# A change to a kernel

A Trainium2 kernel in Tile. Each change is traced through the code before it is run; then its result is given, and at the end why.

## The inputs

From the reference program:

~~~python
D_MODEL = 1024
BATCH = 1
SEQ = 512
DEPTH = 2
GRID_W = 64
CTX_LEN = 256
D_MIX = D_MODEL
N_MIXERS = 4
GROUP_W = D_MIX // N_MIXERS
N_PARTS = 10
D_IN = N_PARTS * GROUP_W
CONV_A_K = 31
DIFF_HEADS = 4
DIFF_DQK = GROUP_W // (2 * DIFF_HEADS)
DIFF_DV = 2 * DIFF_DQK
ROPE_HALF = DIFF_DQK // 2
ROPE_BASE = 10000.0
Q_BLOCK = 128
CHUNK = 128
SG_GROUPS = 4
SG_DIM = GROUP_W // SG_GROUPS
CONV_D_K = 3
D_FF = 4 * D_MODEL
EPS = 1e-6
kernel_name = 'hybrid_parallel_group_dit_block'
_drawn_inputs = setup_inputs
def setup_inputs(seed: int = 0) -> dict:
    key = jax.random.key(seed)
    ks = jax.random.split(key, 32)
    def nrm(k, shape, scale):
        return jax.random.normal(k, shape, jnp.float32) * scale
    def gain(k, shape):
        return 1.0 + nrm(k, shape, 0.05)
    return {
        'x': nrm(ks[0], (BATCH, SEQ, D_MODEL), 1.0),
        'c': nrm(ks[1], (BATCH, D_MODEL), 1.0),
        'ctx': nrm(ks[2], (BATCH, CTX_LEN, D_MODEL), 1.0),
        'c_ctx': nrm(ks[3], (D_MODEL,), 1.0),
        'ada_w': nrm(ks[4], (DEPTH, D_MODEL, 6 * D_MODEL), 0.5 * D_MODEL ** -0.5),
        'ada_b': nrm(ks[5], (DEPTH, 6 * D_MODEL), 0.01),
        'norm1_g': gain(ks[6], (DEPTH, D_MODEL)),
        'norm2_g': gain(ks[7], (DEPTH, D_MODEL)),
        'w_in': nrm(ks[8], (DEPTH, D_MODEL, D_IN), D_MODEL ** -0.5),
        'conv_a_w': nrm(ks[9], (DEPTH, CONV_A_K, GROUP_W), CONV_A_K ** -0.5),
        'conv_a_b': nrm(ks[10], (DEPTH, GROUP_W), 0.01),
        'ln_a_g': gain(ks[11], (DEPTH, GROUP_W)),
        'ln_a_b': nrm(ks[12], (DEPTH, GROUP_W), 0.01),
        'lam_q1': nrm(ks[13], (DEPTH, DIFF_DQK), 0.1),
        'lam_k1': nrm(ks[14], (DEPTH, DIFF_DQK), 0.1),
        'lam_q2': nrm(ks[15], (DEPTH, DIFF_DQK), 0.1),
        'lam_k2': nrm(ks[16], (DEPTH, DIFF_DQK), 0.1),
        'subln_g': gain(ks[17], (DEPTH, DIFF_DV)),
        'sg_ln_g': gain(ks[18], (DEPTH, GROUP_W)),
        'sg_ln_b': nrm(ks[19], (DEPTH, GROUP_W), 0.01),
        'sg_w': nrm(ks[20], (DEPTH, SG_GROUPS, CHUNK, CHUNK), CHUNK ** -0.5),
        'sg_b': gain(ks[21], (DEPTH, SG_GROUPS, CHUNK)),
        'conv_d_w': nrm(ks[22], (DEPTH, CONV_D_K, GROUP_W), CONV_D_K ** -0.5),
        'w_out': nrm(ks[23], (DEPTH, D_MIX, D_MODEL), D_MIX ** -0.5),
        'mlp_w1': nrm(ks[24], (DEPTH, D_MODEL, D_FF), D_MODEL ** -0.5),
        'mlp_w2': nrm(ks[25], (DEPTH, D_FF, D_MODEL), D_FF ** -0.5),
        'final_g': gain(ks[26], (D_MODEL,)),
    }
def setup_inputs(seed=0):
    import zlib
    import numpy as np
    out = dict(_drawn_inputs(seed))
    spreads = {}
    factors = {'conv_a_b': 8.0,
     'ln_a_g': 7.343,
     'ln_a_b': 64.0,
     'lam_q1': 8.0,
     'lam_k1': 27.147,
     'lam_q2': 8.0,
     'lam_k2': 8.0,
     'subln_g': 7.619,
     'sg_ln_g': 8.0,
     'sg_ln_b': 64.0,
     'sg_b': 7.574,
     'norm2_g': 3.571}
    for name, (base, spread) in spreads.items():
        noise = np.random.default_rng([zlib.crc32(name.encode()), seed]).standard_normal(out[name].shape)
        drawn = base * np.exp(spread * noise) if base else spread * noise
        out[name] = __import__('jax').numpy.asarray(drawn.astype(out[name].dtype))
    for name, factor in factors.items():
        out[name] = (out[name] * factor).astype(out[name].dtype)
    return out
~~~

## The kernel

This version passes the check below. Parts that the changes do not touch are left out, as marked.

~~~python
import heapq
import math
from contextlib import ExitStack
import concourse.bass as bass
import concourse.tile as tile
from concourse import mybir
from concourse._compat import with_exitstack
F32 = mybir.dt.float32
F32R = mybir.dt.float32r
BF16 = mybir.dt.bfloat16
AF = mybir.ActivationFunctionType
ALU = mybir.AluOpType
AX = mybir.AxisListType
PSUM = bass.MemoryType.PSUM
D = 1024
NL = 512
NC = 256
NT = NL + NC
DEPTH = 2
EPS = 1e-6
NBUF = 45
NPAD = 5
PADW = 15 + NL + 15 + NC + 15
RESERVE = 2
POOL_TAPS = 12
N_ATT = 12
ADA_GAP = (6000.0, 6000.0, 6000.0)
X_PAD = 3
N_MORE = 4
SPILL = (4, 5, 6)
SAVE_GAP = 4000.0
POOL_K = (1, 3, 5, 7)
RES_MOD = 2
SLACK = 0.0
CTX_LAG = 1
START = (0, "x", 4, 5, 1, "w", "c", 6, 7, 2, 8, 9, 3, 10, 11)
ROW0 = ("vp", "vv", "vp", "vv", "vp", "vv", "vp", "vv")
N_WT = 3
N_RAW, N_ARAW = 2, 3
S_G1, S_G2, S_CAW, S_CAB, S_LAG, S_LAB, S_CDW, S_SUB, S_ADAB = 0, 8, 16, 78, 80, 82, 84, 90, 91
N_SMALL = 91 + 48
GELU_C = 0.044715
GELU_S = math.sqrt(2.0 / math.pi)
SQ_D = 32.0 ** -0.5
K_OUT = [0, 1, 4, 5, 6, 7, 2, 3]
PRIO = {
    "weight_split": 1, "pe_main": 50, "ada_row": 45, "ada_rest": 45,
    "conv_dve": 30, "conv_pool": 30, "conv_norm": 20,
    "ev_aval": 10, "ev_agate": 10, "ev_cg": 10, "ev_xin": 10, "ev_bg": 3, "ev_u": 12, "ev_sv": 12, "ev_v": 8, "ev_qk": 8,
    "attention": 9, "attn_sub": 9, "attn_unit": 8, "attn_pv": 7, "attn_norm": 6,
    "residual": 10, "residual_ap": 14, "split_y": 2, "norm_third": 4, "norm_split": 3, "on_pool": 3, "affine": 3,
    "ev_ff": 10, "two": 14, "final_norm": 3, "group": 1, "ada_start": 2, "ada_turn": 1, "startup": 20, "cond_bcast": 7,
}
HAM_NS, HAM_COLS = 10240 / 3, 3060
class Ev:
    def __init__(self):
        self.t = None
        self.waiting = []
class Plan:
    def __init__(self):
        self.now = 0.0
        self.heap = []
        self.seq = 0
        self.prio = {}
        self.cols = {}
        self.current = 0
        self.asked = {e: [] for e in ("pe", "dve", "act", "pool")}
        self.taken = {e: False for e in self.asked}
        self.serving = {e: False for e in self.asked}
        self.taken["dma"] = False
        self.clock = {"pe": 0.0, "dve": 0.0, "act": 0.0, "pool": 0.0, "dma": 1700.0}
    def spawn(self, gen, at=None, prio=None):
        if gen not in self.prio:
            self.prio[gen] = PRIO.get(gen.__name__, self.current) if prio is None else prio
        self.seq += 1
        heapq.heappush(self.heap, (self.now if at is None else at, self.seq, gen))
    def op(self, eng, ns, lat=70.0):
        t = max(self.now, self.clock[eng]) + ns
        self.clock[eng] = t
        self.taken[eng] = False
        return t + lat
    def pe(self, cols, ns):
        w = int(max(self.now, self.clock["pe"]) / HAM_NS)
        if self.cols.get(w - 1, 0) < HAM_COLS:
            ns *= 2
        self.cols[w] = self.cols.get(w, 0) + cols
        return self.op("pe", ns, 150)
    def turn(self, eng):
        q = self.asked[eng]
        if not q and not self.taken[eng] and self.clock[eng] <= self.now:
            self.taken[eng] = True
            return
        ev = Ev()
        self.seq += 1
        heapq.heappush(q, (self.current, self.seq, ev))
        if not self.serving[eng]:
            self.serving[eng] = True
            self.spawn(self.serve(eng), prio=0)
        yield ev
    def serve(self, eng):
        while self.asked[eng]:
            if self.clock[eng] > self.now:
                yield self.clock[eng]
                continue
            if not self.taken[eng]:
                self.taken[eng] = True
                self.fire(heapq.heappop(self.asked[eng])[2])
            yield self.now
        self.serving[eng] = False
    def fire(self, ev, t=None):
        ev.t = self.now if t is None else max(t, self.now)
        for g in ev.waiting:
            self.spawn(g, ev.t)
        ev.waiting = []
    def run(self):
        while self.heap:
            t, _, g = heapq.heappop(self.heap)
            self.now = max(self.now, t)
            self.current = self.prio[g]
            try:
# ... lines 121 to 125 left out
            if isinstance(r, Ev):
                if r.t is None:
                    r.waiting.append(g)
                else:
                    self.spawn(g, max(r.t, self.now))
            else:
                self.spawn(g, max(r, self.now))
class Res:
    def __init__(self, plan, n, reserve=0, name=""):
        self.plan, self.free, self.reserve, self.name = plan, n, reserve, name
        self.queue = []
    def get(self, n=1, long=False):
        ev = Ev()
        self.queue.append((n, long, ev))
        self.serve()
        return ev
    def serve(self):
        rest = []
        for n, long, ev in self.queue:
            if self.free - n >= (self.reserve if long is True else int(long)):
                self.free -= n
                self.plan.fire(ev)
            else:
                rest.append((n, long, ev))
        self.queue = rest
    def put(self, n=1, at=None):
        def g():
            yield self.plan.now if at is None else at
            self.free += n
            self.serve()
        self.plan.spawn(g())
@with_exitstack
def hybrid_dit_kernel(
# ... lines 159 to 161 left out
    ctxT: bass.AP,
    ccol: bass.AP,
    ada0: bass.AP,
    adaT: bass.AP,
    small: bass.AP,
    fing: bass.AP,
    sgc: bass.AP,
    lamp: bass.AP,
    rope: bass.AP,
    ident: bass.AP,
    w_in: bass.AP,
    wo1: bass.AP,
# ... lines 174 to 177 left out
):
    nc = tc.nc
    P = Plan()
    const = ctx.enter_context(tc.tile_pool(name="const", bufs=1))
    ring = ctx.enter_context(tc.tile_pool(name="ring", bufs=3))
    pool = ctx.enter_context(tc.tile_pool(name="pool", bufs=NBUF))
    tiny = ctx.enter_context(tc.tile_pool(name="tiny", bufs=3))
    psp = ctx.enter_context(tc.tile_pool(name="psp", bufs=2, space=PSUM))
    ps1 = ctx.enter_context(tc.tile_pool(name="ps1", bufs=1, space=PSUM))
# ... lines 187 to 192 left out
    r_ring = Res(P, 3, name="ring")
    r_acc = Res(P, 2, name="acc")
    r_s = Res(P, 2, name="s")
    r_T = Res(P, 1, name="T")
    r_pv = Res(P, 1, name="pv")
    def buf(shape, dt=F32, name="buf"):
        return pool.tile(shape, dt, tag="u", name=name)
    def pad(name, dt=F32):
        return pool.tile([128, PADW], dt, tag="pad", bufs=NPAD, name=name)
    def bits(ap):
        return ap.bitcast(F32)
    def width(ap):
        n = 1
        for d in ap.shape[1:]:
            n *= d
        return n
    def v_tt(out, in0, in1, op):
        yield from P.turn("dve")
        nc.vector.tensor_tensor(out=out, in0=in0, in1=in1, op=op)
        return P.op("dve", 68 + 1.042 * width(out))
    def v_stt(out, in0, s, in1, op0, op1):
        yield from P.turn("dve")
        nc.vector.scalar_tensor_tensor(out=out, in0=in0, scalar=s, in1=in1, op0=op0, op1=op1)
        return P.op("dve", 130 + 1.042 * width(out))
    def v_ts(out, in0, s1, s2, op0, op1=None, psum=False):
        yield from P.turn("dve")
        if op1 is None:
            nc.vector.tensor_scalar(out=out, in0=in0, scalar1=s1, scalar2=None, op0=op0)
        else:
            nc.vector.tensor_scalar(out=out, in0=in0, scalar1=s1, scalar2=s2, op0=op0, op1=op1)
        return P.op("dve", 68 + (1.042 if psum else 0.52) * width(out))
    def v_copy(out, in_):
        yield from P.turn("dve")
        nc.vector.tensor_copy(out, in_)
        return P.op("dve", 68 + 0.52 * width(out))
    def act(out, in_, func, bias=None, scale=1.0, accum=None):
        kw = {}
        ptr = 0
        if bias is not None:
            kw["bias"] = bias
            ptr += 1
        if not isinstance(scale, float):
            ptr += 1
        if accum is not None:
            kw["accum_out"] = accum
            ptr += 1
        yield from P.turn("act")
        nc.scalar.activation(out=out, in_=in_, func=func, scale=scale, **kw)
        return P.op("act", 70 + 0.834 * width(out) + 70 * ptr)
    def a_copy(out, in_):
        yield from P.turn("act")
        nc.scalar.copy(out, in_)
        return P.op("act", (95 if width(out) > 600 else 55) + 0.834 * width(out))
    def p_tt(out, in0, in1, op):
        yield from P.turn("pool")
        nc.gpsimd.tensor_tensor(out=out, in0=in0, in1=in1, op=op)
        return P.op("pool", 100 + 2.16 * width(out) if op != ALU.pow else 300 + 165 * width(out))
    def p_ts(out, in0, s1, s2, op0, op1):
        yield from P.turn("pool")
        nc.gpsimd.tensor_scalar(out=out, in0=in0, scalar1=s1, scalar2=s2, op0=op0, op1=op1)
        return P.op("pool", 100 + 1.1 * width(out))
    def mm(out, lhsT, rhs, start, stop, ns=None):
        yield from P.turn("pe")
        nc.tensor.matmul(out, lhsT, rhs, start=start, stop=stop)
        n = width(out)
        passes = 1 if lhsT.dtype == F32R else 4
        return P.pe(n * passes, ns or max(n, 120) * passes / 2.4 + 2.5)
    def dma(out, in_, eng=None):
        (eng or nc.sync).dma_start(out=out, in_=in_)
        return P.op("dma", max(width(out) * 1.43, 60), 2300)
    id_sb = const.tile([128, 128], F32, name="id_sb")
    few = const.tile([128, 9], F32, name="few")
    ones, halves, mhalf, mean_w = few[:, 0:2], few[:, 2:4], few[:, 4:8], few[:, 8:9]
    fin_sb = const.tile([128, 8], F32, name="fin_sb")
    sc = const.tile([128, 8, 2], F32, name="sc")
    cbt = [const.tile([128, D], F32, name=f"cbt{s}") for s in range(2)]
    sm = [const.tile([128, N_SMALL], F32, name=f"sm{l}") for l in range(DEPTH)]
    md = [const.tile([128, 2, 48], F32, name=f"md{l}") for l in range(DEPTH)]
    gain1 = [const.tile([128, 2, 8], F32, name=f"gain1_{l}") for l in range(DEPTH)]
    gain2 = [const.tile([128, 2, 8], F32, name=f"gain2_{l}") for l in range(DEPTH)]
    fl = [const.tile([128, 6], F32, name=f"fl{l}") for l in range(DEPTH)]
    neglam, subg, lah = ([f[:, a:b] for f in fl] for a, b in ((0, 1), (1, 2), (2, 6)))
    caw = [sm[l][:, S_CAW:S_CAW + 62] for l in range(DEPTH)]
    X = {}
    xev = {}
    dram = ctx.enter_context(tc.tile_pool(name="dram", bufs=1, space=bass.MemoryType.DRAM))
    ysave = dram.tile([128, 8, NT], F32, name="ysave")
    xsave = dram.tile([128, 8, NL], F32, name="xsave")
    qk_dram = {(l, p): dram.tile([2, 3, 128, NT], F32, name=f"qk{l}{p}") for l in range(DEPTH) for p in range(2)}
    ev_cb = Ev()
    xp = {"n": NPAD}
    def x_get(k):
        return r_pad.get() if k >= 8 - xp["n"] else r_buf.get(1, True)
    def x_tile(k):
        return pad(f"x{k}") if k >= 8 - xp["n"] else buf([128, NT], name=f"x{k}")
    def x_put(t=None):
        r_pad.put(xp["n"], t)
        r_buf.put(8 - xp["n"], t)
        xp["n"] = X_PAD
    def cond_bcast():
        for s in range(2):
            for half in range(2):
                yield r_acc.get()
                p_ = acc_tile("acc", "cb")
                for j in range(4):
                    t = yield from mm(p_[:, j * 128:(j + 1) * 128], sc[:, half * 4 + j, s:s + 1].to_broadcast([128, 128]), id_sb,
                           True, True)
                yield t
                t = yield from a_copy(cbt[s][:, half * 512:(half + 1) * 512], p_)
                r_acc.put(1, t)
        P.fire(ev_cb, t)
    k_ev = [Ev() for _ in range(8)]
    k_left = [2] * 8
    def k_ready(k, t):
        k_left[k] -= 1
        if not k_left[k]:
            P.fire(k_ev[k], t)
    def ada_start():
        for b in range(4):
            yield r_acc.get()
            pm = acc_tile("acc", "am")
            for k in range(8):
                while not a0_q:
                    yield a0_ev[0]
                raw, t, n = a0_q[0]
                yield t
                a0_q.pop(0)
                t = yield from mm(pm[0:2, 0:256], sc[:, k, :], raw, k == 0, k == 7)
                r_att.put(n, t)
            P.spawn(ada_turn(b, pm, t))
    a0_q = []
    a0_ev = [Ev()]
    a0_done = Ev()
    def start_load(xl):
        def scale(b):
            for k in range(0, 8, 3):
                n = min(3, 8 - k)
                yield r_att.get()
                raw = buf([128, n, 256], name="a0")
                t = dma(raw, ada0[b, :, k:k + n])
                for j in range(n):
                    a0_q.append((raw[:, j], t, int(j == n - 1)))
                ev, a0_ev[0] = a0_ev[0], Ev()
                P.fire(ev)
        def shift(k):
            yield r_araw.get()
            raw = ring.tile([128, D], F32, tag="raw", bufs=N_RAW + N_ARAW, name="raw")
            P.spawn(row_start(k, raw, dma(raw, adaT[0, k])))
        for what in START:
            if what == "x":
                for k in range(8):
                    P.fire(xl[0][k], dma(X[k][:, 0:NL], xT[:, k]))
            elif what == "c":
                for k in range(8):
                    P.fire(xl[1][k], dma(X[k][:, NL:NT], ctxT[:, k]))
            elif what == "w":
                P.spawn(weight_loader())
                yield P.now + 1.0
            elif what < 4:
                yield from scale(what)
            else:
                yield from shift(what - 4)
        P.fire(a0_done)
    def row_start(k, raw, t):
        yield t
        yield ev_cb
        yield from row_work(0, k, ROW0[k], raw)
        t = yield from v_tt(md[0][:, :, k:k + 1], md[0][:, :, k:k + 1],
                            sm[0][:, S_ADAB + k:S_ADAB + k + 1].unsqueeze(1).to_broadcast([128, 2, 1]), ALU.add)
        k_ready(k, t)
    def ada_turn(b, pm, t):
        yield t
        yield r_buf.get()
        m2 = buf([2, 256], name="m2")
        t = yield from a_copy(m2, pm[0:2, 0:256])
        r_acc.put(1, t)
        yield t
        yield r_T.get()
        tp = acc_tile("T", "mt")
        for j in range(2):
            t = yield from mm(tp[:, 2 * j:2 * j + 2], m2[:, j * 128:(j + 1) * 128], id_sb[0:2, 0:2], True, True)
        r_buf.put(1, t)
        yield t
        v = tp[:, 0:4].rearrange("p (j s) -> p s j", j=2)
        r = 8 + 2 * b
        t = yield from v_tt(md[0][:, :, r:r + 2], v,
                 sm[0][:, S_ADAB + r:S_ADAB + r + 2].unsqueeze(1).to_broadcast([128, 2, 2]), ALU.add)
        r_T.put(1, t)
        t = yield from v_stt(gain1[0][:, :, 2 * b:2 * b + 2], md[0][:, :, r:r + 2], 1.0,
                  sm[0][:, S_G1 + 2 * b:S_G1 + 2 * b + 2].unsqueeze(1).to_broadcast([128, 2, 2]), ALU.add, ALU.mult)
        for j in range(2):
            k_ready(2 * b + j, t)
    nc.vector.memset(mhalf, -0.5)
    nc.scalar.activation(out=ones, in_=mhalf[:, 0:2], func=AF.Tanh)
    nc.scalar.dma_start(out=sc, in_=ccol)
    nc.scalar.dma_start(out=id_sb, in_=ident)
    for l in range(DEPTH):
        nc.scalar.dma_start(out=sm[l], in_=small[l])
    nc.scalar.dma_start(out=fin_sb, in_=fing)
    nc.vector.memset(ones, 1.0)
    nc.vector.memset(mean_w, 1.0 / 256.0)
    nc.vector.memset(halves, 0.0)
    nc.vector.memset(halves[0:64, 0:1], 1.0)
    nc.vector.memset(halves[64:128, 1:2], 1.0)
    def ada_row(l, r, engs, done):
        yield ev_cb
        yield r_araw.get()
        raw = ring.tile([128, D], F32, tag="raw", bufs=N_RAW + N_ARAW, name="raw")
        yield dma(raw, adaT[l, r])
        P.fire(done, (yield from row_work(l, r, engs, raw)))
    def row_work(l, r, engs, raw):
        yield r_buf.get()
        dump = buf([128, D], BF16, name="dump")
        t1 = P.now
        for s, e in enumerate(engs):
            if e == "v":
                yield from P.turn("dve")
                nc.vector.tensor_tensor_reduce(
                    out=dump, in0=raw, in1=cbt[s], op0=ALU.mult, op1=ALU.add, scale=1.0, scalar=0.0,
                    accum_out=md[l][:, s, r:r + 1])
                t = P.op("dve", 1140, 160)
                t1 = max(t1, t)
                yield t
            else:
                t = yield from p_tt(raw, raw, cbt[s], ALU.mult)
                yield t
                t = yield from act(raw, raw, AF.Copy, accum=md[l][:, s, r:r + 1])
                t1 = max(t1, t)
                yield t
        r_araw.put(1, t1)
        r_buf.put(1, t1)
        return t1
    def ada_fin(l, a, b, streams):
        for s in streams:
            yield from v_tt(md[l][:, s, a:b], md[l][:, s, a:b], sm[l][:, S_ADAB + a:S_ADAB + b], ALU.add)
            for p, g, dst in ((1, S_G1, gain1), (4, S_G2, gain2)):
                lo, hi = max(a, 8 * p), min(b, 8 * p + 8)
                if lo < hi:
                    yield from v_stt(dst[l][:, s, lo - 8 * p:hi - 8 * p], md[l][:, s, lo:hi], 1.0,
                          sm[l][:, g + lo - 8 * p:g + hi - 8 * p], ALU.add, ALU.mult)
        return P.clock["dve"] + 70
    def layer_consts(l, lam_sb):
        lam_init = 0.8 - 0.6 * math.exp(-0.3 * l)
        pr = lam_sb[:, DEPTH + l, 0:2]
        yield from v_tt(pr, lam_sb[:, l, 0:4:2], lam_sb[:, l, 1:4:2], ALU.mult)
        sm2 = tiny.tile([128, 2], F32, tag="lsm", bufs=1, name="lsm")
        yield from P.turn("dve")
        nc.vector.tensor_reduce(out=sm2, in_=pr, axis=AX.X, op=ALU.add)
        P.op("dve", 140)
        ex = tiny.tile([128, 2], F32, tag="lex", bufs=1, name="lex")
        yield from act(ex, sm2, AF.Exp)
        yield from v_tt(neglam[l], ex[:, 1:2], ex[:, 0:1], ALU.subtract)
        yield from v_ts(neglam[l], neglam[l], -lam_init, None, ALU.add)
        yield from v_ts(caw[l], sm[l][:, S_CAW:S_CAW + 62], 0.5, None, ALU.mult)
        yield from v_ts(lah[l], sm[l][:, S_LAG:S_LAG + 4], 0.5, None, ALU.mult)
        yield from v_ts(subg[l], sm[l][:, S_SUB:S_SUB + 1], 1.0 - lam_init, None, ALU.mult)
    order = []
    wev = []
    wt_ = {}
    def weight_loader():
        for i in range(len(order)):
            yield r_raw.get()
            raw = ring.tile([128, D], F32, tag="raw", bufs=N_RAW + N_ARAW, name="raw")
            t = dma(raw, order[i])
            P.spawn(weight_split(i, raw, t))
            while i - state["split"] > 1:
                yield state["split_ev"]
            if i == 1:
                yield a0_done
    state = {"split": -1, "split_ev": Ev()}
    split_turn = {}
    def weight_split(i, raw, t):
# ... lines 465 to 468 left out
        wh = ring.tile([128, 8, 128], F32R, tag="wh", name="wh")
        whf = wh.rearrange("p k m -> p (k m)")
        wl = ring.tile([128, 8, 128], F32R, tag="wl", name="wl")
# ... lines 472 to 481 left out
    def chunk():
        i = nxt["i"]
        nxt["i"] += 1
        return i
    def mm3(out, wh, wl, ah, al, start, stop):
        yield from mm(out, wh, ah, start, False)
        yield from mm(out, wh, al, False, False)
        return (yield from mm(out, wl, ah, False, stop))
    class Act:
        def __init__(self):
            self.hi = self.lo = self.made = None
            self.ev = [Ev(), Ev(), Ev()]
        def make(self, name):
            self.hi = buf([128, NT], F32R, name=name + "h")
            self.lo = buf([128, NT], F32R, name=name + "l")
    def thirds(t0, n):
        return range(t0 // 256, (t0 + n) // 256)
    def proj(p_, off, units, acts, t0, n):
        for k, ((wh, wl, j), a) in enumerate(zip(units, acts)):
            for s in thirds(t0, n):
                if a.ev[s].t is None or a.ev[s].t > P.now:
                    yield a.ev[s]
            t = yield from mm3(p_[:, t0 - off:t0 - off + n], wh[:, j], wl[:, j], a.hi[:, t0:t0 + n], a.lo[:, t0:t0 + n],
                    k == 0, k == len(units) - 1)
        return t
    def pair(cs, acts, spans, done):
        ps = []
        for c in cs:
            yield wev[c]
            yield r_s.get()
            ps.append(acc_tile("s", "pair"))
        for t0, n in spans:
            ts = [0.0, 0.0]
# ... lines 515 to 526 left out
    def units_of(i):
        wh, wl = wt_[i]
        return [(wh, wl, j) for j in range(8)]
    def acc_tile(kind, name="acc"):
        if kind == "s":
            return psp.tile([128, 1024], F32, tag="s", name=name)
        if kind == "acc":
            return psp.tile([128, 512], F32, tag="acc", name=name)
        return ps1.tile([128, 512], F32, tag=kind, name=name)
    r_ps = {"s": r_s, "acc": r_acc, "T": r_T, "pv": r_pv}
    def token_rstd(st, nb, scale):
        v = tiny.tile([128, 4], F32, tag="rs", name="rs")
        t = yield from v_ts(v[:, 0:nb], st, scale, EPS, ALU.mult, ALU.add, True)
        yield t
        r = tiny.tile([128, 4], F32, tag="rr", name="rr")
        t = yield from p_tt(r[:, 0:nb], v[:, 0:nb], mhalf[:, 0:nb], ALU.pow)
        yield t
        return r
    def rms_bcast(a, n, scale, kind):
        nb = n // 128
        yield r_T.get()
        st = acc_tile("T", "st")
        for b in range(nb):
            t = yield from mm(st[:, b:b + 1], a[:, b * 128:(b + 1) * 128], ones[:, 0:1], True, True)
# ... lines 551 to 559 left out
    def sum_squares(src, evs, n, eng):
        a = None
        for k, ev in enumerate(evs):
            yield ev
            yield r_buf.get()
            sq = buf([128, n], name="sq")
            t = yield from act(sq, src(k), AF.Square)
            yield t
            if a is None:
                a = sq
            else:
                t = yield from (v_tt if eng == "v" else p_tt)(a, a, sq, ALU.add)
                r_buf.put(1, t)
        yield t
        return a
    def norm_tiles(h, ss, t0, n, s, gain, shift, mod_ev, kind, pool_k=()):
# ... lines 576 to 581 left out
        def tile_done(t):
            left[0] -= 1
            if not left[0]:
                r_buf.put(1, t)
        def make(k):
            if h[k].made is None:
                h[k].made = Ev()
                yield r_buf.get(2, 12)
                h[k].make("h")
                P.fire(h[k].made)
            yield h[k].made
        def on_dve():
            for k in range(8):
                if k not in pool_k:
                    yield mod_ev[k]
                    yield from make(k)
                    yield r_buf.get()
                    u = buf([128, n], name="nu")
                    t = yield from v_stt(u, X[k][:, t0:t0 + n], gain[:, s, k:k + 1], a, ALU.mult, ALU.mult)
                    tile_done(t)
                    P.spawn(norm_split(h[k], u, t0, n, shift[:, s, k:k + 1], t))
                    yield t
        def on_pool():
            for k in pool_k:
                yield mod_ev[k]
                yield from make(k)
                yield r_buf.get()
                u = buf([128, n], name="nu")
                t = yield from p_tt(u, X[k][:, t0:t0 + n], a, ALU.mult)
                tile_done(t)
                P.spawn(affine(k, u, t))
                yield t
        def affine(k, u, t):
            yield t
            t = yield from act(u, u, AF.Identity, bias=shift[:, s, k:k + 1], scale=gain[:, s, k:k + 1])
            yield t
            yield from split(h[k], t0, n, u)
            r_buf.put(1)
# ... lines 620 to 622 left out
    def norm_split(hk, u, t0, n, sh, t):
        yield t
        t = yield from act(hk.hi[:, t0:t0 + n], u, AF.Identity, bias=sh)
        yield t
        t = yield from v_stt(hk.lo[:, t0:t0 + n], u, sh, bits(hk.hi[:, t0:t0 + n]), ALU.add, ALU.subtract)
        r_buf.put(1, t)
        for q in thirds(t0, n):
            P.fire(hk.ev[q], t)
    def split(a, t0, n, src):
        t = yield from a_copy(a.hi[:, t0:t0 + n], src)
        yield t
        t = yield from v_tt(a.lo[:, t0:t0 + n], src, bits(a.hi[:, t0:t0 + n]), ALU.subtract)
        for q in thirds(t0, n):
            P.fire(a.ev[q], t)
        yield t
    def gelu2(z, n):
        yield r_buf.get()
        sq = buf([128, n], name="gsq")
        t = yield from act(sq, z, AF.Square)
        yield t
        t = yield from v_stt(sq, sq, 1.0 / GELU_C, z, ALU.add, ALU.mult)
        yield t
        t = yield from act(sq, sq, AF.Tanh, scale=GELU_S * GELU_C)
        yield t
        t = yield from v_stt(z, sq, 1.0, z, ALU.add, ALU.mult)
        r_buf.put(1, t)
        yield t
    W_ORDER = [("cm", 0, 0), ("cm", 1, 0), ("cm", 0, 1), ("cm", 1, 1), ("tm", 6, 0), ("cm", 5, 0), ("cm", 5, 1),
# ... lines 651 to 666 left out
    wev.extend(Ev() for _ in order)
    def free_ring(i):
        wt_.pop(i)
        r_ring.put(1, P.clock["pe"])
    class Layer:
        pass
    def mixers(L):
# ... lines 674 to 696 left out
        alc = {(p, hf): Ev() for p in range(10) for hf in range(2)}
        def ev_aval(hf, p_, t0, n, put=r_acc.put):
            t = yield from a_copy(z[0, hf][:, t0:t0 + n], p_[:, 0:n])
            put(1, t)
            yield t
        def ev_agate(hf, p_, t0, n, put=r_acc.put):
            if t0 == 0:
                yield r_pad.get()
# ... lines 705 to 862 left out
        def stacks(pair):
            src = [qk_dram[l, pair][i].bitcast(F32R) for i in range(2)]
            for hs in range(4):
                yield r_buf.get(2)
                st = [buf([96, NT], F32R, name=nm) for nm in ("qs", "ks")]
                for i, w in enumerate((full, NT)):
                    yield from P.turn("pool")
                    nc.gpsimd.dma_start(out=st[i][:, 0:w], in_=src[i][:, 32 * hs:32 * hs + 32, 0:w])
                    t = P.op("pool", 1030, 2900)
                L.stk[pair][hs] = st
                if hs % 2:
                    P.fire(L.stk_ev[pair, hs // 2], t)
        def ev_v(bp, blks, p_):
            if bp == 0:
                yield r_buf.get(2, True)
                L.v = [buf([128, 3, 256], name=f"v{i}") for i in range(2)]
            for i in range(2):
                b = blks[bp + i]
                t = yield from a_copy(L.v[b // 3][:, b % 3], p_[:, i * 256:(i + 1) * 256])
                P.fire(L.v_ev[b], t)
            r_acc.put(1, t)
            yield t
        r_e = Res(P, 3, name="e")
        r_wt = Res(P, N_WT, name="wt")
        def attn_sub(pair, hh, sub, qt, k0, kn, e, su, done):
# ... lines 888 to 895 left out
            mx = tiny.tile([128, 2], F32, tag="mx", name="mx")
# ... lines 897 to 904 left out
        def attn_unit(pair, hh, qt, k0, kn, wt, qi, done):
# ... lines 906 to 908 left out
            su = tiny.tile([128, 4], F32, tag="su", bufs=5, name="su")
# ... lines 910 to 976 left out
        def more_units():
            yield L.w_done
            yield r_buf.get(N_MORE, True)
            r_att.put(N_MORE)
            r_e.put(N_MORE // 2)
            P.fire(L.more_ev)
        def stack_free(done):
            for ev in done:
                yield ev
            r_buf.put(8)
# ... lines 987 to 1036 left out
        def ev_cg(hf, p_, t0, n):
            t = yield from a_copy(z[8, hf][:, t0:t0 + n], p_[:, 0:n])
            r_acc.put(1, t)
            yield t
# ... lines 1041 to 1055 left out
        def ev_bg(hf, p_, t0, n):
            yield z["d_ev", hf]
            u = L.yf[6 + hf][:, t0:t0 + n]
            t = yield from v_tt(u, p_[:, 0:n], u, ALU.mult)
            r_acc.put(1, t)
            if t0 + n == full:
                P.fire(L.yf_ev[6 + hf], t)
        def sg_load():
            yield r_buf.get(2, True)
            L.sg = [buf([128, 512], name="sgln"), buf([128, 768], name="sgw")]
            dma(L.sg[0], sgc[l, :, 0:512])
            L.sg_t = dma(L.sg[1], sgc[l, :, 512:1280])
            yield r_buf.get(2, True)
            L.sv = [buf([128, 3, 256], name=f"sv{i}") for i in range(2)]
        def ev_sv(bp, blks, p_):
# ... lines 1071 to 1076 left out
            st = tiny.tile([128, 2, 6], F32, tag="bst", name="bst")
            mv = tiny.tile([128, 2, 2], F32, tag="bmv", name="bmv")
# ... lines 1079 to 1192 left out
                    p_ = acc_tile("acc", "tm")
# ... lines 1194 to 1218 left out
                p_ = acc_tile("acc", "w")
# ... lines 1220 to 1254 left out
    def residual(L, p_, off, m, t0, n, part, kind, ev=None):
        s = 1 if t0 >= NL else 0
        yield xev[m]
        yield L.gate_ev[part]
        t = yield from v_stt(X[m][:, t0:t0 + n], p_[:, t0 - off:t0 - off + n], md[L.l][:, s, part * 8 + m:part * 8 + m + 1],
                  X[m][:, t0:t0 + n], ALU.mult, ALU.add)
        if kind:
            r_ps[kind].put(1, t)
        if ev is not None:
            P.fire(ev, t)
        yield t
    def residual_ap(L, p_, off, m, t0, n, part):
        s = 1 if t0 >= NL else 0
        yield L.gate_ev[part]
        yield r_buf.get()
        d = buf([128, n], name="res")
        t = yield from act(d, p_[:, t0 - off:t0 - off + n], AF.Copy, scale=md[L.l][:, s, part * 8 + m:part * 8 + m + 1])
        r_acc.put(1, t)
        yield t
        yield xev[m]
        t = yield from p_tt(X[m][:, t0:t0 + n], X[m][:, t0:t0 + n], d, ALU.add)
        r_buf.put(1, t)
        yield t
    def reload_x(L):
        last = L.last
        for k in range(8):
            if k == 8 - X_PAD:
                for i in range(2):
                    yield L.y[i].ev[0]
            yield x_get(k)
            X[k] = x_tile(k)
            t = dma(X[k][:, 0:NL], xsave[:, k] if last else xT[:, k])
            if not last:
                t = dma(X[k][:, NL:NT], ctxT[:, k])
            P.fire(xev[k], t)
    def save_x(L):
        for a in L.h:
            for ev in a.ev:
                yield ev
        pads = xp["n"]
        xp["n"] = X_PAD
        for k in range(8):
            t = dma(xsave[:, k], X[k][:, 0:NL])
            (r_pad if k >= 8 - pads else r_buf).put(1, t)
            yield P.now + SAVE_GAP
    def out_proj(L):
# ... lines 1301 to 1305 left out
        for m in range(8):
# ... lines 1307 to 1317 left out
            for t0, n in L.segs:
                yield r_acc.get()
                p_ = acc_tile("acc", "wo")
                t = yield from proj(p_, t0, us, [L.y[k] for k in K_OUT[0:6]], t0, n)
                if m % RES_MOD:
                    P.spawn(residual_ap(L, p_, t0, m, t0, n, 2), t)
                else:
                    P.spawn(residual(L, p_, t0, m, t0, n, 2, "acc"), t)
            for c in held:
                free_ring(c)
# ... lines 1328 to 1333 left out
        for s in range(2 if L.last else 3):
# ... lines 1335 to 1337 left out
            for m in range(8):
                yield r_s.get()
                p_ = acc_tile("s", "wo")
                wh, wl = wt_[cs[m // 4]]
                us = [(wh, wl, (m % 4) * 2 + j) for j in range(2)]
# ... lines 1343 to 1347 left out
    def norm_third(L, h, xe, s, gain, shift, mod_ev):
        ss = sum_squares(lambda k: X[k][:, 256 * s:256 * s + 256], [xe[k, s] for k in range(8)], 256, "p")
        yield from norm_tiles(h, ss, 256 * s, 256, 1 if s == 2 else 0, gain, shift, [mod_ev] * 8, "acc", POOL_K)
    def ev_ff(L, f, p_, off, t0, n, kind):
        yield r_buf.get()
        rl = buf([128, n], name="rl")
# ... lines 1354 to 1364 left out
    def mlp(L, nxt_layer):
# ... lines 1366 to 1368 left out
        for g in range(4):
            ff = [Act() for _ in range(8)]
            i = 0
            while i < 8:
                if g == 0 and i == 0:
# ... lines 1374 to 1376 left out
                    yield from pair([chunk(), chunk()], L.h2, [(256 * s, 256) for s in range(ns)],
                                    lambda j, p_, t0, n, kind: ev_ff(L, ff[j], p_, 0, t0, n, kind))
                    i = 2
                    continue
# ... lines 1381 to 1384 left out
                yield r_s.get()
                p_ = acc_tile("s", "w1")
                for t0, n in L.segs:
                    t = yield from proj(p_, 0, units_of(c), L.h2, t0, n)
                P.spawn(ev_ff(L, ff[i], p_, 0, 0, full, "s"), t)
                free_ring(c)
                i += 1
            if g == 3:
                r_buf.put(16, P.clock["pe"])
                L.x3 = {(m, s): Ev() for m in range(8) for s in range(3)}
                for s in range(ns):
# ... lines 1396 to 1399 left out
                    else:
                        P.spawn(final_norm(L, s))
            m = 0
            while m < 8:
                if g == 3 and m == 6:
                    cs = [chunk(), chunk()]
                    for s in range(ns):
                        for j, c in enumerate(cs):
                            if s == 0:
                                yield wev[c]
                            yield r_s.get()
                            p_ = acc_tile("s", "w2")
                            t = yield from proj(p_, 256 * s, units_of(c), ff, 256 * s, 256)
                            P.spawn(residual(L, p_, 256 * s, 6 + j, 256 * s, 256, 5, "s", L.x3[6 + j, s]), t)
# ... lines 1414 to 1418 left out
                yield r_s.get()
                p_ = acc_tile("s", "w2")
                for t0, n in L.segs:
                    t = yield from proj(p_, 0, units_of(c), ff, t0, n)
                def two(p_=p_, m=m, g=g):
                    for i, (t0, n) in enumerate(L.segs):
                        lastseg = i == len(L.segs) - 1
                        yield from residual(L, p_, 0, m, t0, n, 5, "s" if lastseg else None)
                        if g == 3:
                            for q in thirds(t0, n):
                                P.fire(L.x3[m, q])
                P.spawn(two(), t)
                free_ring(c)
                m += 1
            r_buf.put(16, P.clock["pe"])
    def final_norm(L, s):
        ss = sum_squares(lambda k: X[k][:, 256 * s:256 * s + 256], [L.x3[k, s] for k in range(8)], 256, "p")
        a = yield from ss
        rb = yield from rms_bcast(a, 256, 1.0 / D, "acc")
        r_buf.put(1)
        for k in range(8):
            yield r_buf.get()
            o_ = buf([128, 256], name="fo")
            t = yield from v_stt(o_, X[k][:, 256 * s:256 * s + 256], fin_sb[:, k:k + 1], rb[:, 0:256], ALU.mult, ALU.mult)
            yield t
            nc.sync.dma_start(out=outT[:, k, 256 * s:256 * s + 256], in_=o_)
            t = P.op("dma", 400, 2000)
            r_buf.put(1, t)
    layers = []
    for l in range(DEPTH):
        L = Layer()
        L.l, L.last = l, l == DEPTH - 1
        L.mod1_ev, L.mod2_ev = Ev(), Ev()
        L.gate_ev = {2: Ev(), 5: Ev()}
        L.h = [Act() for _ in range(8)]
        L.h2 = [Act() for _ in range(8)]
        layers.append(L)
    def startup():
        L = layers[0]
        yield r_buf.get(8 - NPAD + 16)
        yield r_pad.get(NPAD)
        for a in L.h:
            a.make("h")
            a.made = Ev()
            P.fire(a.made)
        xl = [[Ev() for _ in range(8)] for _ in range(2)]
        th = tiny.tile([128, 8, 2], F32, tag="cth", bufs=1, name="cth")
        yield from act(th, sc, AF.Tanh, scale=0.5)
        yield from v_ts(th, th, 0.5, 0.5, ALU.mult, ALU.add)
        t = yield from v_tt(sc, sc, th, ALU.mult)
        for k in range(8):
            X[k] = x_tile(k)
        P.spawn(start_load(xl))
        P.spawn(cond_bcast())
        yield t
        P.spawn(ada_start())
        yield 6000.0
        def group(t0, n, s):
            ss = sum_squares(lambda k: X[k][:, t0:t0 + n], xl[s], n, "v")
            yield from norm_tiles(L.h, ss, t0, n, s, gain1[0], md[0][:, :, 0:8], k_ev, "pv")
            done[s] = True
            if len(done) == 2:
                x_put()
        done = {}
        P.spawn(group(0, NL, 0))
        P.spawn(group(NL, NC, 1))
        yield r_buf.get()
        lam_sb = buf([128, 2 * DEPTH, 4, 32], name="lam")
        yield dma(lam_sb[:, 0:DEPTH], lamp)
        for l in range(DEPTH):
            yield from layer_consts(l, lam_sb)
        r_buf.put(1, P.clock["dve"])
    def ada_rest():
        L0, L1 = layers
        yield L0.h[7].ev[0]
        def rows(l, parts, engs, gap, streams):
            ds = []
            for part in parts:
                for k in range(8):
                    d = Ev()
                    ds.append(d)
                    P.spawn(ada_row(l, part * 8 + k, engs, d))
                    yield P.now + gap
            for d in ds:
                yield d
        yield from rows(0, (2,), "vp", ADA_GAP[0], (0, 1))
        t = yield from ada_fin(0, 16, 24, (0, 1))
        P.fire(L0.gate_ev[2], t)
        yield from rows(0, (3, 4), "vp", ADA_GAP[1], (0, 1))
        t = yield from ada_fin(0, 24, 40, (0, 1))
        P.fire(L0.mod2_ev, t)
        yield from rows(0, (5,), "vp", ADA_GAP[2], (0, 1))
        t = yield from ada_fin(0, 40, 48, (0, 1))
        P.fire(L0.gate_ev[5], t)
        yield L0.h2[0].ev[2]
        yield from rows(1, (0, 1), "vv", 9000.0, (0, 1))
        t = yield from ada_fin(1, 0, 16, (0, 1))
        P.fire(L1.mod1_ev, t)
# ... lines 1517 to 1522 left out
    def pe_main():
        for i, L in enumerate(layers):
            yield from mixers(L)
            yield from out_proj(L)
            yield from mlp(L, layers[i + 1] if i + 1 < DEPTH else None)
        finished.append(1)
    L0 = layers[0]
# ... lines 1530 to 1533 left out
    assert finished, (nxt, [(r.name, r.free, [(q[0], q[1]) for q in r.queue]) for r in
                            (r_buf, r_raw, r_ring, r_acc, r_s, r_T, r_pv)])
def _host(inputs):
    import numpy as np
    f = lambda n: np.asarray(inputs[n])
    L = DEPTH
# ... lines 1540 to 1542 left out
    out["ctxT"] = f("ctx")[0].T.reshape(8, 128, NC).transpose(1, 0, 2)
    out["ccol"] = np.stack([f("c")[0], f("c_ctx")]).reshape(2, 8, 128).transpose(2, 1, 0)
    a0 = f("ada_w")[0, :, D:2 * D].reshape(8, 128, 4, 256).transpose(2, 1, 0, 3)
    out["ada0"] = np.ascontiguousarray(a0)
    out["adaT"] = f("ada_w").transpose(0, 2, 1).reshape(L, 48, 128, D)
    sub = np.concatenate([f("subln_g"), f("subln_g")], axis=1)[:, :, None]
    taps = lambda a, n: a.transpose(0, 2, 1).reshape(L, 2, 128, n).transpose(0, 2, 1, 3).reshape(L, 128, 2 * n)
    out["small"] = np.concatenate(
        [col(f("norm1_g")), col(f("norm2_g")), taps(f("conv_a_w"), 31), col(f("conv_a_b")), col(f("ln_a_g")),
         col(f("ln_a_b")), taps(f("conv_d_w"), 3), sub, col(f("ada_b"))], axis=2)
    out["fing"] = f("final_g").reshape(8, 128).T
    bc = lambda a: np.broadcast_to(a[:, None, :], (L, 128, a.shape[-1]))
    sgw = f("sg_w").transpose(0, 3, 1, 2).reshape(L, 128, 512)
# ... lines 1556 to 1567 left out
    out["rope"] = np.stack([np.cos(ang), sign * np.sin(ang)], axis=1).astype(np.float32)
    out["ident"] = np.eye(128, dtype=np.float32)
    wi = f("w_in").reshape(L, 8, 128, 10, 2, 128).transpose(0, 3, 4, 2, 1, 5).reshape(L, 10, 2, 128, D)
    wt = f("w_in").reshape(L, 2, 4, 128, 10, 256).transpose(0, 4, 1, 3, 2, 5).reshape(L, 10, 2, 128, D)
# ... lines 1572 to 1579 left out
def kernel(**inputs):
# ... lines 1581 to 1586 left out
    for name, a in arrays.items():
        args[name] = nc.dram_tensor(name, a.shape, mybir.dt.from_np(a.dtype), kind="ExternalInput").ap()
    args["outT"] = nc.dram_tensor("outT", (128, 8, NL), F32, kind="ExternalOutput").ap()
# ... lines 1590 to 1595 left out
~~~

## The check

Each version is built for the chip and then run in the instruction-level simulator with its race detector on. The run must end, and the outputs must be finite and agree with the reference within bounds. A version can fail by a data race, a semaphore race, a deadlock, NaN or inf, wrong values, a read of memory that it has not written, or a refusal by the build. The simulator fills memory that was never written with NaN and refuses most reads of bytes that still belong to an earlier tile. Tile gives a tile its slot at its first write; tiles of one tag take their slots in the order in which the code first writes them, while other ready work may be reordered; a deadlock over slots is found when the kernel is built. The race detector takes semaphore waits and drains, with what follows from them, as order. Queue order serves between TensorE's matmuls and transposes, except in the row-tile case below; on another engine it does not order a compute instruction's write after an earlier compute instruction's read, whatever the distance. It also counts as data races, when nothing orders them, two engines on one PSUM bank and 32-partition quadrant, reads included; two matmuls from different row tiles of one tiling mode into one bank and quadrant; and two Pool instructions in which different Q7 cores both read or both write the same 16 partitions, the cores being counted from each operand's start partition. A wait on an engine's compute instruction covers its earlier compute instructions. Most reads of SBUF or PSUM bytes last written under another tensor's name are refused, padding included.

## Change 1, to the kernel above

~~~diff
--- before.py
+++ after.py
@@ -32,9 +32,10 @@
 POOL_K = (1, 3, 5, 7)
 RES_MOD = 2
 SLACK = 0.0
-CTX_LAG = 1
-START = (0, "x", 4, 5, 1, "w", "c", 6, 7, 2, 8, 9, 3, 10, 11)
-ROW0 = ("vp", "vv", "vp", "vv", "vp", "vv", "vp", "vv")
+CTX_LAG = 2
+WARM = 3
+START = (0, "p", "x", 4, 5, 1, "w", "c", 6, 7, 2, 8, 9, 3, 10, 11, "q")
+ROW0 = ("vp",) * 8
 N_WT = 3
 N_RAW, N_ARAW = 2, 3
 S_G1, S_G2, S_CAW, S_CAB, S_LAG, S_LAB, S_CDW, S_SUB, S_ADAB = 0, 8, 16, 78, 80, 82, 84, 90, 91
@@ -49,7 +50,7 @@
     "ev_aval": 10, "ev_agate": 10, "ev_cg": 10, "ev_xin": 10, "ev_bg": 3, "ev_u": 12, "ev_sv": 12, "ev_v": 8, "ev_qk": 8,
     "attention": 9, "attn_sub": 9, "attn_unit": 8, "attn_pv": 7, "attn_norm": 6,
     "residual": 10, "residual_ap": 14, "split_y": 2, "norm_third": 4, "norm_split": 3, "on_pool": 3, "affine": 3,
-    "ev_ff": 10, "two": 14, "final_norm": 3, "group": 1, "ada_start": 2, "ada_turn": 1, "startup": 20, "cond_bcast": 7,
+    "ev_ff": 10, "two": 14, "final_norm": 3, "group": 1, "ada_start": 2, "ada_turn": 1, "startup": 20, "cond_bcast": 7, "row_start": 5, "on_dve": 4,
 }
 HAM_NS, HAM_COLS = 10240 / 3, 3060
 class Ev:
@@ -339,7 +340,12 @@
             raw = ring.tile([128, D], F32, tag="raw", bufs=N_RAW + N_ARAW, name="raw")
             P.spawn(row_start(k, raw, dma(raw, adaT[0, k])))
         for what in START:
-            if what == "x":
+            if what == "p":
+                dma(sm[0], small[0])
+            elif what == "q":
+                dma(sm[1], small[1])
+                dma(fin_sb, fing)
+            elif what == "x":
                 for k in range(8):
                     P.fire(xl[0][k], dma(X[k][:, 0:NL], xT[:, k]))
             elif what == "c":
@@ -384,11 +390,9 @@
             k_ready(2 * b + j, t)
     nc.vector.memset(mhalf, -0.5)
     nc.scalar.activation(out=ones, in_=mhalf[:, 0:2], func=AF.Tanh)
-    nc.scalar.dma_start(out=sc, in_=ccol)
-    nc.scalar.dma_start(out=id_sb, in_=ident)
-    for l in range(DEPTH):
-        nc.scalar.dma_start(out=sm[l], in_=small[l])
-    nc.scalar.dma_start(out=fin_sb, in_=fing)
+    sc_t = dma(sc, ccol)
+    id_t = dma(id_sb, ident)
+    nc.vector.memset(cbt[0][:, 0:512], 0.0)
     nc.vector.memset(ones, 1.0)
     nc.vector.memset(mean_w, 1.0 / 256.0)
     nc.vector.memset(halves, 0.0)
@@ -1455,23 +1459,26 @@
         layers.append(L)
     def startup():
         L = layers[0]
+        xl = [[Ev() for _ in range(8)] for _ in range(2)]
         yield r_buf.get(8 - NPAD + 16)
         yield r_pad.get(NPAD)
+        for k in range(8):
+            X[k] = x_tile(k)
+        P.spawn(start_load(xl))
         for a in L.h:
             a.make("h")
             a.made = Ev()
             P.fire(a.made)
-        xl = [[Ev() for _ in range(8)] for _ in range(2)]
+        for i in range(WARM):
+            yield r_acc.get()
+            r_acc.put(1, (yield from mm(acc_tile("acc", "warm"), cbt[0][:, 0:128], cbt[0][:, 0:512], True, True)))
+        yield sc_t
         th = tiny.tile([128, 8, 2], F32, tag="cth", bufs=1, name="cth")
         yield from act(th, sc, AF.Tanh, scale=0.5)
         yield from v_ts(th, th, 0.5, 0.5, ALU.mult, ALU.add)
         t = yield from v_tt(sc, sc, th, ALU.mult)
-        for k in range(8):
-            X[k] = x_tile(k)
-        P.spawn(start_load(xl))
-        P.spawn(cond_bcast())
-        yield t
-        P.spawn(ada_start())
+        P.spawn(ada_start(), t)
+        P.spawn(cond_bcast(), max(t, id_t))
         yield 6000.0
         def group(t0, n, s):
             ss = sum_squares(lambda k: X[k][:, t0:t0 + n], xl[s], n, "v")
~~~

### Trace

1. The diff, hunk by hunk.
 - Constants: `CTX_LAG` becomes 2, `WARM = 3` is new, `START` gains `"p"` (second) and `"q"` (last), and `ROW0` becomes `"vp"` for all eight rows.
 - `PRIO` gains `row_start` 5 and `on_dve` 4.
 - `start_load`: `"p"` loads `sm[0]`; `"q"` loads `sm[1]` and `fin_sb`.
 - Preamble: `sc` and `id_sb` are loaded through `dma` on the sync queue. The scalar-queue loads of `sm[0]`, `sm[1]` and `fin_sb` are removed. `cbt[0][:, 0:512]` is set to zero.
 - `startup`: the X tiles and `start_load` move first, three matmuls go into tag `acc`, then comes `yield sc_t`, and `ada_start` and `cond_bcast` get explicit start times.

2. `CTX_LAG` has its uses in lines left out, so nothing is claimed about it.

3. Warm matmuls: operands are `cbt[0][:, 0:128]` and `cbt[0][:, 0:512]`, fp32 in SBUF, output [128, 512] fp32 = 2048 bytes, one bank. The Trainium skill's PSUM page limits one matmul output to a bank, and this fits exactly. Who writes the operand? `nc.vector.memset(cbt[0][:, 0:512], 0.0)` is emitted before `startup` runs. The later write is `a_copy(cbt[s][:, half * 512:...], p_)`, a write after a read that Tile tracks by access. Trip 3 reuses the slot of trip 1, and both writers are TensorE in queue order. Each has `start=True`, so no stale sum matters. `r_acc.get()` and `r_acc.put` pair on every trip. Closed.

4. `sc` and `id_sb`: both loads are emitted before any generator runs, so the tanh, the matmuls and the transposes come after them in the code. `cond_bcast` starts at `max(t, id_t)`, and the in-place `v_tt(sc, sc, th, ALU.mult)` is emitted before both spawns. Closed.

5. `ROW0`: with `"vp"`, stream 0 reads `raw` on VectorE. Stream 1 then multiplies `raw` in place on Pool and sums on ScalarE with `accum`. Stream 0 is emitted first, so it reads the unmodified row. Operands are SBUF, which is legal for Pool. Closed.

6. `sm[0]`: is it written before its first reader is emitted? `scale(0)` asks for three `r_att` units, and then `"p"` follows at once. Its early readers are `ada_turn` (after the eight matmuls of a block, with `sc` ready near 4.5 µs), `row_start` (after its row's DMA and `ev_cb`) and `layer_consts(0)` (after 6 µs). `"p"` is emitted near plan time 0. Closed.

7. `sm[1]`: which instruction reads it first? `startup` ends with `for l in range(DEPTH): yield from layer_consts(l, lam_sb)`. For l = 1 this emits `v_ts(caw[l], sm[l][:, S_CAW:S_CAW + 62], 0.5, None, ALU.mult)`, then the `S_LAG` and `S_SUB` reads. `caw[l]` is itself `sm[l][:, S_CAW:S_CAW + 62]`, so the first one is in place. No event ties this to `"q"`: the only waits before it are `yield 6000.0`, `r_buf.get()`, the `lam` DMA and engine turns. The order of emission must therefore come from plan times.

8. Plan time of the `lam` load. The DMA clock starts at 1700. By 6000 it has taken:
 - `sc` 60, `id_sb` 183, `scale(0)` 2929, `sm[0]` 199
 - x 8 × 732 = 5857
 - rows 0 and 1 2929, `scale(1)` 2929
 - two weights 2929
 - context 2929
 - row 2 1464

 That is about 24.1 µs. Taking `r_araw` as `N_ARAW` = 3 units (its line is left out), entry `7` (row 3) blocks there. The `lam` load adds 256 × 1.43 = 366 and 2300 latency, so `layer_consts(0)` starts near 26.8 µs; call it T. Unseen early loads would move T and the following rows alike. A stalled `r_buf.get()` is unlikely: startup takes 19 of the 45 slots, and if 12 serve `r_att`, about 14 stay free.

9. Plan time of `"q"`. It stands behind eight `shift` calls with three `raw` units, so the eighth call needs the releases of rows 0 to 4. Row 3 is issued only when row 0 is released. Row 0's data arrives at 12.4 + 2.3 = 14.7 µs; 1.14 on VectorE, 2.3 on Pool and 1.0 on ScalarE follow, so it is released near 19 µs. At that moment the DMA clock already includes `lam`, so row 3 arrives no earlier than T + 1.5. Next come `scale(2)` (2.9) and row 4 (1.5), so row 4 arrives no earlier than T + 5.9. Its own work takes 1.14 + 2.3 + 1.0, so its release and `"q"` come no earlier than about T + 10.4, near 37 µs.

10. Could `layer_consts` be held back beyond T + 10.4? Its turns have priority 20, the lowest. Up to the first `sm[1]` read it needs about 13 VectorE turns of about 0.1 µs each and two ScalarE turns. Higher VectorE work in the window:
 - rows 2, 3, 4 and 5: 4.6 µs
 - group 0's k = 2 and 3: about 1.9 µs
 - group 1's k = 0 to 3: about 2.3 µs
 - small `ada_turn` operations

 That is about 8 µs out of 10.4. Group 1's sum of squares falls before T, because the context arrives by 25 µs. The work also comes in bursts. Row 2's product is done near 27.6 and row 3's near 29.5, and row 2 does not unlock its norm until near 31, after Pool and ScalarE, so VectorE has idle time between. `serve` hands every idle turn to whoever asks. All of `layer_consts` fits well before 37 µs, some of it before row 4 even arrives.

11. Consequence: the in-place `v_ts` on `sm[1]` is emitted while no instruction has written `sm[1]`. The removed loop `nc.scalar.dma_start(out=sm[l], in_=small[l])` was what wrote it earlier. Tile orders accesses as emitted, so the later DMA becomes a write after this read and cannot serve it. The conv taps, the layer-norm pair and the `subg` column are read as never-written memory. The later DMA would also restore `sm[1]`'s taps without the factor 0.5, while `lah[1]` and `subg[1]` stay made from garbage.

12. `fin_sb`: `final_norm` of the last layer reads it long after `"q"`. `sm[1]`'s `S_ADAB` and `S_G1` readers follow `L0.h2[0].ev[2]`, also late. Both close.

13. Weighing: the warm matmuls, the moved `sc` and `id_sb` loads, and `sm[0]` close. `sm[1]` does not: its read is emitted about 6 to 10 µs of plan time before its load, with nothing tying them. The plan is deterministic, so this would recur on every run. The remaining doubt lies in the left-out resource counts and early loads. The forecast is a read of memory never written; a NaN would be its later symptom.

Verdict before the run: it reads memory that it has not written, or goes out of bounds (chance of passing: 14 in 100).

### Result

The version read memory that it had not written, or went out of bounds.

~~~text
RuntimeError: Attempt to read data for sbuf tensor sm1_82 (id: 13) accessed memory that's uninitialized
~~~

## Trying a fix

Steps 7 to 11 found this fault: tensor `sm1_82` is `sm[1]`, which `layer_consts(1, lam_sb)` reads before `"q"` emits `dma(sm[1], small[1])`. The repair can tie that call to the load; `a0_done`, fired after the last entry of `START`, does so and keeps the load late.

~~~diff
--- before.py
+++ after.py
@@ -1494,4 +1494,6 @@
         yield dma(lam_sb[:, 0:DEPTH], lamp)
         for l in range(DEPTH):
+            if l:
+                yield a0_done
             yield from layer_consts(l, lam_sb)
         r_buf.put(1, P.clock["dve"])
~~~

`a0_done` fires only after `"q"` has emitted the load, so the reads of `sm[1]` follow it in the code and Tile orders them. Layer 0 is not held. The `lam` buffer stays taken longer; `start_load` needs row releases that each take a buffer, but about a dozen should stay free, so no cycle is likely. The unseen uses of `CTX_LAG`, and emission orders that the new plan shifts, remain the main doubt. Chance of passing: 82 in 100.

The patched version passed the check.

The run confirms that emitting the `sm[1]` load first clears the refusal; the patched version was not run on a chip. The patch cures the fault, with `"q"` still last. It gives up the early work of layer 1's constants, which now waits for the whole `START` loop, and holds the `lam` buffer meanwhile. Loading `sm[1]` at `"p"` should also serve (not run). The forecast's dozen free buffers rests on left-out counts.

## Why change 1 failed

The rule that never-written memory may as a rule not be read comes from the check; the emission order comes from the code. Before the change, the preamble loop loaded both `sm` tiles before any generator ran. A chip would be harmed (not run): `lah[1]` and `subg[1]` come from stale bytes, and the late DMA leaves the taps of `sm[1]` without their factor 0.5.

The trace in hindsight. The forecast was right. Steps 7 to 11 decided it.

Step 10 is false in "priority 20, the lowest": `PRIO` gives `ada_row` and `ada_rest` 45 and `pe_main` 50, and the heap serves smaller numbers first. Its "about 13 VectorE turns" recounts to 11 before the first `sm[1]` read, 12 with it. Its VectorE costs are too low: `on_dve` and `norm_split` each emit a `v_stt` per k, so group 0's k = 2 and 3 take about 2.7 µs, not 1.9, and group 1's k = 0 to 3 about 3.2, not 2.3, which with the four rows makes about 10.4 of the 10.4 µs before the small `ada_turn` operations are added, so "about 8 µs" is too low. Step 7's list of the only waits leaves out `r_pad.get`, `r_acc.get` and `sc_t`, none of which depends on `"q"`. None of these changes the outcome.

The times 24.1, 26.8 and T + 10.4 µs recount correctly. Steps 8 and 9 rested on the left-out `r_araw` count and on unseen early loads. The result settles that the read comes before the load; the exact times remain a model.

To carry over. When a constant's load moves from the preamble into a scheduled generator, check that each first reader is emitted after that load; Tile cannot make an earlier-emitted read wait for it. A wait on an event fired after the load secures this, while an order that rests on plan times alone, as for `sm[0]`, holds only as long as those times do.
